# Token-mixing layers: Fourier, differential attention, gated recurrences and an MLP

A Trainium2 kernel in raw Bass, and a series of changes to it. Each change is traced through the code, then its result is given.

Each engine runs its own program, and the programs meet through counting semaphores and, for PE, ACT and DVE, at `rendezvous`. SP loads weight units into two slots of `Wraw`; ACT copies each into `Whi`, Pool subtracts to form `Wlo`, and PE multiplies into the PSUM regions `acc(0)` and `acc(1)`, which ACT or DVE evacuates. The counts `lo_ready`, `hi_ready`, `w_loaded`, `w_free`, `acc_ready` and `acc_free` order this pipeline over all phases. Attention runs on two slots of `qs`, `prob` and `probT`, with scores in the low PSUM banks and transposes in banks 6 and 7. On ACT, DVE and Pool, conflicting accesses of one engine to the same buffer are ordered by `drain()` or by a wait that returns through another engine.

## The inputs

The reference program's inputs, by name, type and shape:

~~~text
x: float32 [1, 1024, 1024]
c: float32 [1, 1024]
ctx: float32 [1, 256, 1024]
c_ctx: float32 [1024]
norm_g: float32 [2, 1024]
ada_w: float32 [2, 1024, 3072]
ada_b: float32 [2, 3072]
even_w_in: float32 [1, 1024, 3072]
even_q_norm: float32 [1, 64]
even_k_norm: float32 [1, 64]
even_lambda_q1: float32 [1, 64]
even_lambda_k1: float32 [1, 64]
even_lambda_q2: float32 [1, 64]
even_lambda_k2: float32 [1, 64]
even_subln: float32 [1, 128]
even_w_out: float32 [1, 1024, 1024]
odd_w_in: float32 [1, 1024, 4096]
odd_conv_w: float32 [1, 3, 1024]
odd_w_out: float32 [1, 1024, 1024]
lb_logits_2: float32 [1, 1024]
norm_mix_2: float32 [1, 1024]
w_in_2: float32 [1, 1024, 8192]
conv_w_2: float32 [1, 4, 1024]
conv_b_2: float32 [1, 1024]
w_r_2: float32 [1, 4, 256, 256]
b_r_2: float32 [1, 1024]
w_i_2: float32 [1, 4, 256, 256]
b_i_2: float32 [1, 1024]
lam_2: float32 [1, 1024]
hg_norm_2: float32 [1, 128]
w_out_2: float32 [1, 1024, 1024]
norm_mlp_2: float32 [1, 1024]
w_up_2: float32 [1, 1024, 4096]
w_down_2: float32 [1, 4096, 1024]
norm_final_2: float32 [1024]
~~~

## The kernel

This version passes the check below. Parts that the changes do not touch are left out, as marked.

~~~python
import concourse.bass as bass
from concourse import mybir
import numpy as np
F32 = mybir.dt.float32
F32R = mybir.dt.float32r
I32 = mybir.dt.int32
ALU = mybir.AluOpType
ACT = mybir.ActivationFunctionType
AX = mybir.AxisListType
P = 128
D = 1024
N = 1024
NC = 256
NK = NC + N
KT = D // P
NT = N // P
GRID_W = 64
GROUPS = 4
HEADS = 4
DH = 64
HG_HEADS = 8
LEVELS = 7
EPS = 1e-6
LAM_INIT = 0.8 - 0.6 * float(np.exp(-0.3 * 0))
SCALE = DH ** -0.5
F_MIN = 1e-30
RG_C = 8.0
# ... lines 28 to 33 left out
HALF_ROWS = ("even_q_norm", "even_k_norm")
LAMBDAS = ("even_lambda_q1", "even_lambda_k1", "even_lambda_q2", "even_lambda_k2")
def columns_of(params):
    at, out = 0, {}
    for name, rows in params:
        out[name] = at
        at += rows
    return out, at
COL1, N1 = columns_of(PARAMS1)
COL2, N2 = columns_of(PARAMS2)
PHASES = [("four", 4), ("q", 4), ("k", 4), ("v", 4), ("g", 8), ("eo", 8), ("oi", 32), ("oo", 8),
          ("rg", 32), ("hg", 40), ("ho", 8), ("mlp", 64)]
BASE = {}
# ... lines 47 to 50 left out
UNITS = _at
def shape_tables():
# ... lines 53 to 71 left out
    for lev in range(LEVELS):
        L = 1 << lev
# ... lines 74 to 80 left out
def build(nc, I, out_dram, x_scratch):
    names = {}
    def sem(name):
        if name not in names:
            names[name] = nc.alloc_semaphore(name)
        return names[name]
    base = 16512
    def at(name, offset, shape, dt=F32):
        return nc.alloc_sbuf_tensor_at(name, [P] + list(shape), dt, offset=base + offset)
    KB = 1024
# ... lines 91 to 101 left out
    M = at("M", c0 + 2560, [48, 2])
# ... lines 103 to 108 left out
    ZERO = Dv[:, 24:32]
    LB = Dv[:, 32:40]
    OMLB = Dv[:, 40:48]
    SPL = Dv[:, 48:56]
    EPSC = Dv[:, 56:57]
    NLAM = Dv[:, 57:58]
    SUBG = Dv[:, 58:59]
    NSPL = Dv[:, 64:72]
# ... lines 117 to 119 left out
    Y = at("Y", y0, [KT, N])
    X = at("X", x0, [KT, N])
# ... lines 122 to 131 left out
    AB = at("AB", x0, [NT, GROUPS, 2, P])
# ... lines 133 to 182 left out
    PS = nc.alloc_psum_tensor("PS", [P, 4096], F32)
    def acc(s):
        return PS[:, s * 1024:(s + 1) * 1024]
    def bank(b, n=512, off=0):
        return PS[:, b * 512 + off:b * 512 + off + n]
    w_loaded = [sem("w_loaded0"), sem("w_loaded1")]
# ... lines 189 to 193 left out
    def got(eng, i, n, b):
        eng.wait_ge(acc_ready, i * n + (b + 1))
    NORM = {"nx": 0, "nc": 1, "n1": 2, "n2": 3, "n3": 4, "n4": 5}
    SPLIT = {"eo": 0, "oo": 1, "ho": 2, "mlp": 3}
    def evacuated(eng, i, n, b):
        eng.wait_ge(acc_free[b % 2], i * (n // 2) + (b // 2 + 2))
    phase_end = sem("phase_end")
    met = {"pe": 0, "act": 0, "dve": 0}
    def rendezvous(name, eng):
        met[name] += 1
        eng.drain().then_inc(phase_end, 1)
        eng.wait_ge(phase_end, 3 * met[name])
    nW = I
    def mat(ap):
        return ap.rearrange("(k p) m -> p k m", p=P)
    w_in0 = mat(nW["even_w_in"][0])
    odd_in = mat(nW["odd_w_in"][0])
    w_in2 = mat(nW["w_in_2"][0])
    squares = {"eo": mat(nW["even_w_out"][0]), "oo": mat(nW["odd_w_out"][0]), "ho": mat(nW["w_out_2"][0])}
    w_up = mat(nW["w_up_2"][0])
    w_down = nW["w_down_2"][0].rearrange("(c k p) m -> p c k m", p=P, k=KT)
    w_r = nW["w_r_2"][0].rearrange("b (k p) m -> p b k m", p=P)
    w_i = nW["w_i_2"][0].rearrange("b (k p) m -> p b k m", p=P)
    ada = nW["ada_w"].rearrange("l (k p) m -> p l k m", p=P)
    def sp_program(sp):
        def unit_from(u, slot, dst, src):
            need = sp.snap(u + 1)
            sp.wait_ge(sem("rows_cleared"), 1)
            sp.wait_ge(lo_ready, need)
            sp.dma_start(dst, src).then_inc(w_loaded[slot], 16)
        def units(phase, n_iter, cols, m):
            n = len(cols)
            with sp.Fori(1, n_iter + 1) as i:
                for j, (off, step) in enumerate(cols):
                    col = sp.snap(i * step + (off - step))
                    unit_from(i * n + (BASE[phase] + j - n), j % 2, Wraw[:, j % 2, :, :], m[:, :, bass.ds(col, P)])
        sp.dma_start(basic[:, :], nW["basic"]).then_inc(sem("const_loaded"), 16)
        sp.wait_ge(sem("rows_cleared"), 1)
        for r, params in enumerate((PARAMS1, PARAMS2)):
            a = 0
            for name, cnt in params:
                src = nW[name]
                width = 64 if name in HALF_ROWS or name in LAMBDAS else 128
                if len(src.shape) > 1:
                    src = src.rearrange("a b c -> (a b c)" if len(src.shape) == 3 else "a b -> (a b)")
# ... lines 239 to 244 left out
        for t in range(NT + 2):
            sp.wait_ge(sem("xs_free"), t + 1)
            sp.dma_start(xs[:, t % 2, :], xr[:, t, :] if t < NT else cr[:, t - NT, :]).then_inc(sem(f"xs_loaded{t % 2}"), 16)
            if t < 4:
                sp.dma_start(adaW[:, t, :, :], ada[:, 0, :, t * 256:(t + 1) * 256]).then_inc(sem(f"ada_loaded{t}"), 16)
        with sp.Fori(1, 6) as i:
            layer = sp.snap(i // 3)
            for s in range(4):
                col = sp.snap((i % 3) * 1024 + s * 256)
                sp.wait_ge(sem("rows_cleared"), 1)
                sp.wait_ge(sem("ada_free"), i * 4 + (s + 1))
                sp.dma_start(adaW[:, s, :, :], ada[:, bass.ds(layer, 1), :, bass.ds(col, 256)].rearrange(
                    "p l k m -> p (l k) m")).then_inc(sem(f"ada_loaded{s}"), 16)
        units("four", 2, [(0, 256), (128, 256)], w_in0)
        units("q", 2, [(512, 256), (640, 256)], w_in0)
        units("k", 2, [(1024, 256), (1152, 256)], w_in0)
        units("v", 2, [(1536, 256), (1664, 256)], w_in0)
        units("g", 4, [(2048, 256), (2176, 256)], w_in0)
        units("eo", 4, [(0, 256), (128, 256)], squares["eo"])
        units("oi", 8, [(1024, 128), (2048, 128), (3072, 128), (0, 128)], odd_in)
        units("oo", 4, [(0, 256), (128, 256)], squares["oo"])
        with sp.Fori(0, 4) as i:
            for j, off in enumerate([0, 128, 1024, 1152, None, None, 6144, 6272]):
                u = i * 8 + (BASE["rg"] + j)
                if off is None:
                    blk = sp.snap(i * 1)
                    m = (w_r, w_i)[j - 4]
                    unit_from(u, j % 2, Wraw[:, j % 2, 0:4, :].rearrange("p (k m) c -> p k (m c)", k=2),
                              m[:, bass.ds(blk, 1), :, :].rearrange("p b k m -> p (b k) m"))
                else:
                    col = sp.snap(i * 256 + off)
                    unit_from(u, j % 2, Wraw[:, j % 2, :, :], w_in2[:, :, bass.ds(col, P)])
        with sp.Fori(0, 4) as i:
            for j in range(10):
                col = sp.snap(i * 256 + ((2048, 3072, 4096, 5120, 7168)[j % 5] + 128 * (j // 5)))
                unit_from(i * 10 + (BASE["hg"] + j), j % 2, Wraw[:, j % 2, :, :], w_in2[:, :, bass.ds(col, P)])
        units("ho", 4, [(0, 256), (128, 256)], squares["ho"])
# ... lines 282 to 296 left out
    def pool_program(pool):
        def split(u, slot, tiles=KT):
            pool.wait_ge(hi_ready, u + 1)
            pool.tensor_tensor(Wlo[:, slot, 0:tiles, :], Wraw[:, slot, 0:tiles, :],
                               Whi[:, slot, 0:tiles, :].bitcast(F32), ALU.subtract).then_inc(lo_ready, 1)
        def splits(a, b):
            with pool.Fori(0, (b - a) // 2) as i:
                for s in range(2):
                    split(i * 2 + (a + s), (a + s) % 2)
        pool.sem_inc(lo_ready, 2)
        splits(0, BASE["eo"])
        pool.wait_ge(phase_end, 2 * 3)
        pool.memset(qs[:, :, :, :], 0.0)
        pool.drain()
        with pool.Fori(0, 16) as j:
            for s in range(2):
                h, c = pool.snap(j // 4), pool.snap((j % 4) * 256 + s * 128)
                pool.wait_ge(sem("qs_free"), j * 2 + (s + 1))
                for m in range(2):
                    r = slice(64 * m, 64 * m + 64)
                    pool.tensor_copy(qs[r, s, m, :].rearrange("p (a n) -> p a n", a=1), qT[r, bass.ds(h, 1), bass.ds(c, P)]).then_inc(sem("qs_ready"), 1)
                    pool.drain()
        splits(BASE["eo"], BASE["rg"])
        with pool.Fori(0, 4) as i:
            for j in range(8):
                split(i * 8 + (BASE["rg"] + j), j % 2, 4 if j in (4, 5) else KT)
        splits(BASE["hg"], UNITS)
    gate = lambda l: 24 * l + 16
    COPY, IDN, SQRT, SQUARE = ACT.Copy, ACT.Identity, ACT.Sqrt, ACT.Square
    def act_program(act):
        def split(u, slot, load, tiles=KT):
            act.wait_ge(w_loaded[slot], load)
            act.wait_ge(w_free, u + 1)
            act.activation(Whi[:, slot, 0:tiles, :], Wraw[:, slot, 0:tiles, :], COPY).then_inc(hi_ready, 1)
        def split_next(i, n, b, tiles=KT):
            b += 1
            if b < UNITS:
                split(i * n + b, b % 2, i * (8 * n) + 16 * (b // 2 + 1), tiles)
        def norm(tag, src, n, tiles_hi, shift, b0, after=None):
            if after:
                act.wait_ge(sem("x_final"), SPLIT[after] + 1)
            for k in range(KT):
                act.wait_ge(sem("sq_free"), KT * NORM[tag] + k + 1)
                act.activation(sq2[:, k % 2, 0:n] if tag == "n4" else sq[:, k % 2, 0:n], src[:, k, 0:n], SQUARE).then_inc(sem("sq_ready"), 1)
            act.wait_ge(sem("ssq_ready"), NORM[tag] + 1)
            act.activation(Rn[:, 0:n], bank(b0, n), SQRT, bias=EPSC, scale=1.0 / D).then_inc(sem("rms_root"), 1)
            if tiles_hi is None:
                return
            for k in range(KT):
                act.wait_ge(sem("scaled"), KT * NORM[tag] + k + 1)
                act.activation(tiles_hi[:, k, 0:n], tn[:, k % 2, 0:n], IDN, bias=shift(k)).then_inc(sem("norm_hi"), 1)
        def split_y(tag):
            for k in range(KT):
                act.activation(Hh[:, k, :], Y[:, k, :], COPY).then_inc(sem("y_hi"), 1)
        act.wait_ge(sem("p1_ready"), 1)
        act.activation(cs[:, :, 0], P1[:, COL1["c"]:COL1["c"] + 8], ACT.Silu).then_inc(sem("cs_ready"), 1)
        act.activation(cs[:, :, 1], P1[:, COL1["c_ctx"]:COL1["c_ctx"] + 8], ACT.Silu).then_inc(sem("cs_ready"), 1)
        act.wait_ge(sem("lb_shifted"), 1)
        act.activation(small[:, 0:8], small[:, 0:8], ACT.Exp).then_inc(sem("lb_exp"), 1)
        act.wait_ge(sem("lam_abs"), 1)
        act.activation(small[:, 32:40], small[:, 24:32], ACT.Exp, scale=-1.0).then_inc(sem("lam_exp"), 1)
        for t in range(NT + 2):
            act.wait_ge(sem("xt_ready"), t + 1)
            dst = X[:, :, t * P:(t + 1) * P] if t < NT else Xc[:, :, (t - NT) * P:(t - NT + 1) * P]
            act.activation(dst, acc(t % 2).rearrange("p (k n) -> p k n", k=KT), COPY).then_inc(sem("xt_free"), 1)
        act.drain()
        act.dma_start(x_scratch, X[:, :, :].rearrange("p k n -> p (k n)")).then_inc(sem("x_saved"), 16)
        act.wait_ge(sem("lamsum"), 1)
        act.activation(small[:, 8:10], bank(7, 2), ACT.Exp).then_inc(sem("lamexp"), 1)
        norm("nx", X, N, Hh, lambda k: M[:, k, 0:1], 4)
        norm("nc", Xc, NC, Hch, lambda k: M[:, k, 1:2], 6)
        act.dma_start(chan[:, :], nW["chan_dft"]).then_inc(sem("chan_loaded"), 16)
        split(0, 0, 16)
        rendezvous("act", act)
        with act.Fori(0, 2) as i:
            for s in range(2):
                split_next(i, 2, BASE["four"] + s)
                act.wait_ge(acc_ready, i * 2 + (s + 1))
                act.wait_ge(sem("uf_free"), i * 2 + (s + 1))
                act.activation(uf[:, s, :], acc(s), COPY).then_inc(acc_free[s], 1)
        tok = nW["token_dft"].rearrange("c (k p) n -> p c k n", p=P)
        with act.Fori(0, 2) as j:
            for q in range(16):
                col = act.snap(j * 512)
                act.wait_ge(sem("piece_free"), j * 16 + (q + 1))
                act.dma_start(piece[:, q % 8, :], tok[:, q % 2, q // 2, bass.ds(col, 512)]).then_inc(sem(f"piece_loaded{q % 8}"), 16)
        act.wait_ge(sem("fourier_free"), 3)
        act.dma_start(rope[:, :, :], nW["rope"].rearrange("p (a n) -> p a n", a=2)).then_inc(sem("rope_loaded"), 16)
        for ph, n in (("q", N), ("k", NK)):
            with act.Fori(0, 2) as i:
                for s in range(2):
# ... lines 388 to 390 left out
                    if ph == "k":
                        act.wait_ge(sem("ctx_ready"), i * 2 + (s + 1))
                        act.activation(qsq[:, N:NK], bank(6, NC), SQUARE)
                    act.drain().then_inc(sem("qsq_ready"), 1)
                    act.wait_ge(sem("qssq"), i * 2 + ((0 if ph == "q" else 4) + s + 1))
# ... lines 396 to 423 left out
        def exps(i, s):
            act.wait_ge(sem("prob_free"), i + (s + 1))
            for m in range(2):
                act.wait_ge(sem("negmax"), i * 2 + (2 * s + m + 1))
                act.activation(prob[:, s, m, :], PS[:, 1536 * m:1536 * m + NK], ACT.Exp, bias=acol[:, s, 2 + m:3 + m],
                               scale=SCALE, accum_out=acol[:, s, 4 + m:5 + m]).then_inc(sem("exp_ready"), 1)
        def back(i, s):
            for g in range(3):
                n = 4 if g < 2 else 2
                act.wait_ge(sem("pt_psum"), i * 3 + (3 * s + g + 1))
                if g == 0:
                    act.wait_ge(sem("probT_free"), i + (s + 1))
                act.activation(probT[:, s, 4 * g:4 * g + n, :], bank(6 + g % 2, n * P).rearrange("p (t n) -> p t n", n=P),
                               COPY).then_inc(sem("pt_ready"), 1)
            act.wait_ge(sem("o_psum"), i + (s + 1))
            act.activation(obig[:, i + s, :], bank(7, P), IDN,
                           scale=acol[:, s, 6:7]).then_inc(sem("o_ready"), 1)
        exps(0, 0)
        with act.Fori(0, 15) as j:
# ... lines 443 to 477 left out
        with act.Fori(0, 4) as i:
# ... lines 479 to 491 left out
            split_next(i, 8, b + 4, 4)
            got(act, i, 8, b + 4)
            act.activation(ra[:, 1, :], bank(4, N), ACT.Sigmoid, bias=P2[:, bass.ds(i * 2 + (COL2["b_r_2"] + 1), 1)]).then_inc(sem("rg_psum_read"), 1)
            act.activation(ra[:, 0, :], acc(0), ACT.Sigmoid, bias=P2[:, bass.ds(i * 2 + COL2["b_r_2"], 1)]).then_inc(acc_free[0], 1)
            split_next(i, 8, b + 5)
            got(act, i, 8, b + 5)
            act.activation(Y[:, i * 2 + 1, :], bank(6, N), ACT.Sigmoid, bias=P2[:, bass.ds(i * 2 + (COL2["b_i_2"] + 1), 1)]).then_inc(sem("rg_psum_read"), 1)
            act.activation(Y[:, i * 2, :], acc(1), ACT.Sigmoid, bias=P2[:, bass.ds(i * 2 + COL2["b_i_2"], 1)]).then_inc(acc_free[1], 1)
            for m in range(2):
                act.drain()
                act.wait_ge(sem("ru_free"), i * 2 + (m + 1))
                act.activation(ru[:, :], ra[:, m, :], ACT.Tanh, scale=NSPL[:, bass.ds(i * 2 + m, 1)])
                act.drain()
                act.activation(ra[:, m, :], ra[:, m, :], ACT.Exp, scale=SPL[:, bass.ds(i * 2 + m, 1)]).then_inc(sem("a_ready"), 1)
                act.wait_ge(sem("w_ready"), i * 2 + (m + 1))
                act.activation(ru[:, :], xp[:, 3:3 + N], SQRT).then_inc(sem("root_ready"), 1)
            for m in range(2):
                split_next(i, 8, b + 6 + m)
                got(act, i, 8, b + 6 + m)
                act.wait_ge(sem("scan_done"), i * 2 + (2 + m + 1))
                act.activation(ra[:, m, :], acc(m), ACT.Sigmoid).then_inc(acc_free[m], 1)
        act.dma_start(mk[:, :, :].rearrange("p a b -> p (a b)"), nW["masks"]).then_inc(sem("mk_loaded"), 16)
        rendezvous("act", act)
        with act.Fori(0, 4) as i:
# ... lines 516 to 549 left out
        def mlp_chunk(c, last):
            for k in range(8):
                split_next(c, 16, BASE["mlp"] + k)
                got(act, c, 16, BASE["mlp"] + k)
                act.wait_ge(sem("ut_free"), c * 8 + (k + 1))
                act.activation(ut[:, k % 2, :], acc(k % 2), ACT.Relu).then_inc(acc_free[k % 2], 1)
                act.wait_ge(sem("usq_ready"), c * 8 + (k + 1))
                act.activation(Uh[:, k, :], sq2[:, k % 2, :], COPY).then_inc(sem("uh_ready"), 1)
            for k in range(8):
                if not (last and k == 7):
                    split_next(c, 16, BASE["mlp"] + 8 + k)
# ... lines 561 to 569 left out
    def dve_program(dve):
        stt, tt, ts = dve.scalar_tensor_tensor, dve.tensor_tensor, dve.tensor_scalar
        def norm(tag, src, n, hi, lo, gain, shift):
            dve.wait_ge(sem("rms_root"), NORM[tag] + 1)
            dve.reciprocal(Rn[:, 0:n], Rn[:, 0:n])
            dve.drain()
            for k in range(KT + 1):
                if k < KT:
                    dst = tn[:, k % 2, 0:n] if hi is not None else src[:, k, 0:n]
                    dve.drain()
                    stt(dst, src[:, k, 0:n], gain(k), Rn[:, 0:n], ALU.mult, ALU.mult).then_inc(sem("scaled"), 1)
                if k > 0 and hi is not None:
                    j = k - 1
                    dve.drain()
                    dve.wait_ge(sem("norm_hi"), KT * NORM[tag] + j + 1)
                    stt(lo[:, j, 0:n], tn[:, j % 2, 0:n], shift(j), hi[:, j, 0:n].bitcast(F32), ALU.add,
                        ALU.subtract).then_inc(sem("norm_lo"), 1)
        def split_y(tag):
            for k in range(KT):
                dve.wait_ge(sem("y_hi"), KT * SPLIT[tag] + k + 1)
                tt(Hl[:, k, :], Y[:, k, :], Hh[:, k, :].bitcast(F32), ALU.subtract).then_inc(sem("y_lo"), 1)
        def residual(tag, layer):
            with dve.Fori(0, 4) as i:
                for s in range(2):
                    got(dve, i, 2, BASE[tag] + s)
                    k = i * 2 + s
                    if layer is None:
                        tt(X[:, k, :], X[:, k, :], acc(s), ALU.add).then_inc(acc_free[s], 1)
                    else:
                        stt(X[:, k, :], acc(s), M[:, i * 2 + (gate(layer) + s), 0:1], X[:, k, :], ALU.mult,
                            ALU.add).then_inc(acc_free[s], 1)
            dve.drain().then_inc(sem("x_final"), 1)
        for name, n in (("m_ready", 4), ("ab_ready", 1), ("fourier_free", 1), ("qR_free", 1), ("ctx_free", 1),
                        ("v_out", 1), ("sg_free", 2), ("oT_free", 2), ("cgs_free", 1), ("osg_free", 1),
                        ("scan_done", 2), ("ru_free", 1), ("head_done", 1), ("ut_free", 2)):
            dve.sem_inc(sem(name), n)
        dve.memset(rows[:, :, :], 0.0).then_inc(sem("rows_cleared"), 1)
        dve.memset(ZERO, 0.0)
        dve.memset(EPSC, EPS)
# ... lines 609 to 656 left out
        with dve.Fori(0, 6) as i:
            for s in range(4):
                dve.wait_ge(sem("ada_psum"), i * 4 + (s + 1))
                k = i * 8 + 2 * s
                bias = P1[:, bass.ds(k + COL1["ada_b"], 2)].rearrange("p (a b) -> p a b", b=1).to_broadcast([P, 2, 2])
                tt(M[:, bass.ds(k, 2), :], bank(4 + s, 4, 256).rearrange("p (a b) -> p a b", b=2), bias, ALU.add).then_inc(sem("m_ready"), 1)
        dve.drain()
        for dst, l, c in ((A0, 0, 0), (A0c, 0, 1), (A1, 1, 0)):
# ... lines 665 to 680 left out
        for j in range(2):
            dve.wait_ge(sem("fourier_psum"), j + 1)
            dve.tensor_copy(Y[:, 0:4, j * 512:(j + 1) * 512], PS[:, 0:2048].rearrange("p (g n) -> p g n", g=4)).then_inc(sem("fourier_free"), 1)
        dve.wait_ge(sem("rope_loaded"), 16)
        for ph, n, dst, off in (("q", N, qT, 0), ("k", NK, kT, NC)):
            g = P1[:, COL1[f"even_{ph}_norm"]:COL1[f"even_{ph}_norm"] + 1]
            with dve.Fori(0, 2) as i:
                for s in range(2):
# ... lines 689 to 692 left out
                    if ph == "k":
                        stt(kT[:, i * 2 + s, 0:NC], bank(6, NC), g, qR[:, N:NK], ALU.mult, ALU.mult).then_inc(sem("ctx_free"), 1)
                    dve.drain().then_inc(sem("qR_free"), 1)
                    dve.stream_shuffle(qzs[:, :], qz[:, :], SWAP16)
# ... lines 697 to 714 left out
        def front(i, s):
            for m in range(2):
                dve.wait_ge(sem("s_psum"), i * 2 + (2 * s + m + 1))
                dve.reduce_max(acol[:, s, m:m + 1], PS[:, 1536 * m:1536 * m + NK], AX.X)
                dve.drain()
                ts(acol[:, s, 2 + m:3 + m], acol[:, s, m:m + 1], -SCALE, None, ALU.mult).then_inc(sem("negmax"), 1)
        def combine(i, s):
            dve.wait_ge(sem("exp_ready"), i * 2 + (2 * s + 2))
            dve.reciprocal(acol[:, s, 6:8], acol[:, s, 4:6])
            dve.drain()
            stt(acol[:, s, 8:9], acol[:, s, 4:5], acol[:, s, 7:8], NLAM, ALU.mult, ALU.mult)
            dve.drain()
            stt(prob[:, s, 0, :], prob[:, s, 1, :], acol[:, s, 8:9], prob[:, s, 0, :], ALU.mult, ALU.add).then_inc(sem("weights_ready"), 1)
        front(0, 0)
        combine(0, 0)
# ... lines 730 to 734 left out
        combine(30, 1)
        dve.wait_ge(sem("o_ready"), 32)
        for q in range(4):
            o8 = obig[:, 8 * q:8 * q + 8, :]
# ... lines 739 to 782 left out
        residual("oo", 1)
        norm("n2", X, N, Hh, Hl, lambda k: P1[:, COL1["norm_mix_2"] + k:COL1["norm_mix_2"] + k + 1], lambda k: ZERO[:, 0:1])
        rendezvous("dve", dve)
        dve.memset(xp[:, :], 0.0)
        dve.drain().then_inc(sem("xp_free"), 1)
        with dve.Fori(0, 4) as i:
            b = BASE["rg"]
            for m in range(2):
                w = [P2[:, bass.ds(i * 2 + (COL2["conv_w_2"] + 8 * t + m), 1)] for t in range(4)]
                cb = P2[:, bass.ds(i * 2 + (COL2["conv_b_2"] + m), 1)]
                evacuated(dve, i, 8, b + m)
                ts(xc[:, m, :], xp[:, 3:3 + N], w[3], cb, ALU.mult, ALU.add)
                for t in (2, 1, 0):
                    dve.drain()
                    ins = stt(xc[:, m, :], xp[:, t:t + N], w[t], xc[:, m, :], ALU.mult, ALU.add)
                ins.then_inc(sem("xc_ready"), 1)
                if m == 0:
                    dve.drain().then_inc(sem("xp_free"), 1)
                dve.wait_ge(sem("xch_ready"), i * 2 + (m + 1))
                tt(xcl[:, m, :], xc[:, m, :], xch[:, m, :].bitcast(F32), ALU.subtract).then_inc(sem("xcl_ready"), 1)
            for m in range(2):
                dve.drain()
                evacuated(dve, i, 8, b + 5)
                yf = Y[:, i * 2 + m, :]
                tmp = xp[:, 3:3 + N]
                dve.wait_ge(sem("a_ready"), i * 2 + (m + 1))
                tt(tmp, ra[:, m, :], ra[:, m, :], ALU.mult)
                tt(yf, yf, xc[:, m, :], ALU.mult)
                dve.drain()
                stt(tmp, tmp, 1.0, ru[:, :], ALU.add, ALU.mult).then_inc(sem("w_ready"), 1)
                dve.wait_ge(sem("root_ready"), i * 2 + (m + 1))
                tt(yf, yf, ru[:, :], ALU.mult).then_inc(sem("ru_free"), 1)
                dve.drain()
                dve.tensor_tensor_scan(tmp, ra[:, m, :], yf, 0.0, ALU.mult, ALU.add)
                dve.drain()
                tt(yf, tmp, gel[:, m, :], ALU.mult).then_inc(sem("scan_done"), 1)
            dve.drain().then_inc(sem("xp_free"), 1)
            for m in range(2):
                evacuated(dve, i, 8, b + 6 + m)
                tt(Y[:, i * 2 + m, :], Y[:, i * 2 + m, :], ra[:, m, :], ALU.mult)
            dve.drain()
        rendezvous("dve", dve)
        dve.wait_ge(sem("mk_loaded"), 16)
        with dve.Fori(0, 4) as i:
            for s in range(2):
                b = BASE["hg"] + 5 * s
                hd = i * 2 + s
                omlb, lb = OMLB[:, bass.ds(hd, 1)], LB[:, bass.ds(hd, 1)]
                dve.memset(hR[:, :], 1.0)
                evacuated(dve, i, 10, b + 1)
                ts(hF[:, :], hF[:, :], omlb, lb, ALU.mult, ALU.add)
                ts(hk[:, :], hk[:, :], omlb, None, ALU.mult).then_inc(sem("hk_ready"), 1)
# ... lines 835 to 839 left out
                for lev in range(LEVELS):
                    L = 1 << lev
                    v = lambda x: x.rearrange("p (b two l) -> p b two l", two=2, l=L)
                    F4, R4, Z4 = v(hF[:, :]), v(hR[:, :]), v(hZ[:, lev % 2, :])
                    dve.drain()
                    dve.wait_ge(sem("z_free"), i * 14 + (7 * s + lev + 1))
                    tt(Z4[:, :, 1, :], v(hq[:, :])[:, :, 1, :], F4[:, :, 1, :], ALU.mult)
                    tt(Z4[:, :, 0, :], v(hk[:, :])[:, :, 0, :], R4[:, :, 0, :], ALU.mult).then_inc(sem("z_ready"), 1)
                    dve.drain()
                    nb = N // (2 * L)
                    tt(R4[:, :, 0, :], R4[:, :, 0, :], F4[:, :, 1, L - 1:L].to_broadcast([P, nb, L]), ALU.mult)
                    dve.drain()
                    tt(F4[:, :, 1, :], F4[:, :, 1, :], F4[:, :, 0, L - 1:L].to_broadcast([P, nb, L]), ALU.mult)
                    dve.wait_ge(sem("mk_loaded"), 16)
                    dve.wait_ge(sem("level_psum"), i * 14 + (7 * s + lev + 1))
                    dve.copy_predicated(hP[:, :].rearrange("p (c b two l) -> p c b two l", c=8, two=2, l=L)[:, :, :, 1, :],
                                        mk[:, lev:lev + 1, :].to_broadcast([P, 8, 64]).rearrange("p c (b l) -> p c b l", l=L),
                                        bank(4 + lev % 2).rearrange("p (c b l) -> p c b l", c=8, l=L)).then_inc(sem("level_read"), 1)
                dve.drain().then_inc(sem("scores_ready"), 1)
                tt(hk[:, :], hk[:, :], hR[:, :], ALU.mult).then_inc(sem("kend_ready"), 1)
                tt(hq[:, :], hq[:, :], hF[:, :], ALU.mult)
                dve.drain()
                for c in range(1, 8):
                    dve.wait_ge(sem("kv_psum"), hd + 1)
# ... lines 864 to 871 left out
                dve.reciprocal(hF[:, :], hF[:, :])
                evacuated(dve, i, 10, b + 4)
                tt(hm[:, :], hm[:, :], hg[:, :], ALU.mult)
                dve.drain()
# ... lines 876 to 901 left out
    def pe_program(pe):
        mm = pe.matmul
        def products(i, n, b, rhs, start=0, kt=KT, first=False):
            hi, lo = rhs
            slot = b % 2
            pe.wait_ge(lo_ready, i * n + (b + 3))
            pe.wait_ge(acc_free[slot], i * (n // 2) + (b // 2 + 1))
            for h in range(2):
# ... lines 910 to 918 left out
        def released(ins=None):
            pe.drain().then_inc(w_free, 1)
        def unit(i, n, b, rhs=(Hh, Hl), first=False):
            products(i, n, b, rhs, first=first)
            released()
        def norm_sum(tag, n, b0, ring=None):
            ring = sq if ring is None else ring
            for k in range(KT):
                pe.wait_ge(sem("sq_ready"), KT * NORM[tag] + k + 1)
                for c in range(0, n, 512):
                    w = min(512, n - c)
                    mm(PS[:, b0 * 512 + c:b0 * 512 + c + w], ones, ring[:, k % 2, c:c + w], start=(k == 0), stop=(k == KT - 1))
                pe.drain().then_inc(sem("sq_free"), 1)
            pe.drain().then_inc(sem("ssq_ready"), 1)
# ... lines 933 to 940 left out
        pe.wait_ge(sem("params_loaded"), 16 * n_params)
        pe.transpose(bank(6, N1), rows[0:N1, 0, :], ident[0:N1, 0:N1])
        pe.transpose(bank(6, N2, 128), rows[0:N2, 1, :], ident[0:N2, 0:N2]).then_inc(sem("p_psum"), 1)
        for t in range(NT + 2):
            pe.wait_ge(sem(f"xs_loaded{t % 2}"), 16 * (t // 2 + 1))
            pe.wait_ge(sem("xt_free"), t + 1)
            for k in range(KT):
                ins = pe.transpose(acc(t % 2)[:, k * P:(k + 1) * P], xs[:, t % 2, k * P:(k + 1) * P], ident)
            ins.then_inc(sem("xt_ready"), 1)
            pe.drain().then_inc(sem("xs_free"), 1)
        pe.wait_ge(sem("cs_ready"), 2)
        with pe.Fori(0, 6) as i:
            for s in range(4):
                pe.wait_ge(sem(f"ada_loaded{s}"), i * 16 + 16)
                pe.wait_ge(sem("m_ready"), i * 4 + (s + 1))
                for m in range(2):
                    for k in range(KT):
                        ins = mm(bank(4 + s, 2, 256 + 2 * m), adaW[:, s, k, m * P:(m + 1) * P], cs[:, k, :], start=(k == 0), stop=(k == KT - 1))
                ins.then_inc(sem("ada_psum"), 1)
                pe.drain().then_inc(sem("ada_free"), 1)
        pe.wait_ge(sem("m_ready"), 24 + 4)
        pe.wait_ge(sem("lamprod"), 1)
        mm(bank(7, 2), ones[0:64, :], small[0:64, 16:18], start=True, stop=True).then_inc(sem("lamsum"), 1)
        norm_sum("nx", N, 4)
        norm_sum("nc", NC, 6)
        rendezvous("pe", pe)
        pe.wait_ge(sem("chan_loaded"), 16)
        def chan_dft(i, s):
            pe.wait_ge(acc_free[s], i * 1 + 2)
            pe.wait_ge(sem("ab_ready"), i * 2 + (s + 1))
            for t in range(NT):
                ins = mm(bank(4 + t // 2, 256, (t % 2) * 256), uf[:, s, t * P:(t + 1) * P], chan[:, :], start=True, stop=True)
            ins.then_inc(sem("chan_psum"), 1)
            pe.drain().then_inc(sem("uf_free"), 1)
# ... lines 975 to 979 left out
        with pe.Fori(0, 2) as j:
            for q in range(16):
# ... lines 982 to 984 left out
                for g in range(GROUPS):
                    ins = mm(bank(g), AB[:, q // 2, g, q % 2, :], piece[:, q % 8, :], start=(q == 0), stop=(q == 15))
                if q == 15:
                    ins.then_inc(sem("fourier_psum"), 1)
                pe.drain().then_inc(sem("piece_free"), 1)
        pe.wait_ge(sem("fourier_free"), 3)
        for ph in ("q", "k", "v"):
            with pe.Fori(0, 2) as i:
                for s in range(2):
# ... lines 994 to 1010 left out
                    else:
                        evacuated(pe, i, 2, b)
                        pe.wait_ge(sem("v_out"), i * 2 + (s + 1))
                        for t in range(10):
                            out = bank(4 + t // 4, P, (t % 4) * P) if t < 8 else bank(7, P, (t - 8) * P)
                            ins = pe.transpose(out, qsq[:, t * P:(t + 1) * P], ident)
                        ins.then_inc(sem("v_psum"), 1)
                        pe.drain().then_inc(sem("vfm_free"), 1)
# ... lines 1019 to 1022 left out
        def scores(i, s):
            h = pe.snap(i // 8)
            pe.wait_ge(sem("qs_ready"), i * 2 + (2 * s + 2))
            for m in range(2):
                if not (isinstance(i, int) and i == 0 and s == 0):
                    pe.wait_ge(sem("exp_ready"), i * 2 + (2 * s + m - 1))
                for c in range(0, NK, 512):
                    w = min(512, NK - c)
                    ins = mm(PS[:, 1536 * m + c:1536 * m + c + w].rearrange("p (a n) -> p a n", a=1), qs[:, s, m, :],
                             kT[:, bass.ds(h, 1), c:c + w], start=True, stop=True)
                ins.then_inc(sem("s_psum"), 1)
            pe.drain().then_inc(sem("qs_free"), 1)
        def outputs(i, s):
            hc = pe.snap((i // 8) * P)
            pe.wait_ge(sem("weights_ready"), i + (s + 1))
            for g in range(3):
                first = isinstance(i, int) and i == 0 and s == 0
                if g == 1 and not first:
                    pe.wait_ge(sem("o_ready"), i + s)
                elif g == 2 or not first:
                    pe.wait_ge(sem("pt_ready"), i * 3 + (3 * s + g // 2))
                for t in range(4 * g, min(4 * g + 4, 10)):
                    ins = pe.transpose(bank(6 + g % 2, P, (t % 4) * P), prob[:, s, 0, t * P:(t + 1) * P], ident)
                ins.then_inc(sem("pt_psum"), 1)
            pe.drain().then_inc(sem("prob_free"), 1)
            pe.wait_ge(sem("pt_ready"), i * 3 + (3 * s + 3))
            for t in range(10):
                ins = mm(bank(7, P), probT[:, s, t, :], vT[:, t, bass.ds(hc, P)], start=(t == 0), stop=(t == 9))
            ins.then_inc(sem("o_psum"), 1)
            pe.drain().then_inc(sem("probT_free"), 1)
        scores(0, 0)
        scores(0, 1)
        outputs(0, 0)
        with pe.Fori(1, 16) as j:
            scores(j * 2, 0)
            outputs(j * 2 - 2, 1)
            scores(j * 2, 1)
            outputs(j * 2, 0)
        outputs(30, 1)
        for b in range(8):
            pe.wait_ge(sem("osc_ready"), b + 1)
            pe.wait_ge(sem("oT_free"), b + 1)
            for t in range(4):
                ins = pe.transpose(bank(6 + b % 2, P, t * P), osc[:, b % 2, t, :], ident)
            ins.then_inc(sem("oT_psum"), 1)
            pe.drain().then_inc(sem("osc_free"), 1)
        rendezvous("pe", pe)
        def dense(ph, tag, norm_tag):
            pe.wait_ge(sem("y_lo"), KT * (SPLIT[ph] + 1))
            with pe.Fori(0, 4) as i:
                for s in range(2):
                    unit(i, 2, BASE[ph] + s)
            norm_sum(norm_tag, N, 4)
# ... lines 1076 to 1083 left out
        with pe.Fori(0, 4) as i:
            b = BASE["rg"]
            for j in range(8):
# ... lines 1087 to 1089 left out
                slot = j % 2
                pe.wait_ge(lo_ready, i * 8 + (b + j + 3))
                pe.wait_ge(acc_free[slot], i * 4 + ((b + j) // 2 + 1))
                if j == 4:
# ... lines 1094 to 1106 left out
        with pe.Fori(0, 4) as i:
            for s in range(2):
# ... lines 1109 to 1123 left out
                def level(lev):
                    L = 1 << lev
                    pe.wait_ge(sem("z_ready"), i * 14 + (7 * s + lev + 1))
                    if lev < 2:
                        pe.wait_ge(sem("diag_read"), hd + 1)
                    else:
                        pe.wait_ge(sem("level_read"), i * 14 + (7 * s + lev - 1))
                    for c in range(8):
                        z = hZ[:, lev % 2, c * P:(c + 1) * P]
                        right = z.rearrange("p (b two l) -> p b two l", two=2, l=L)[:, :, 1, :]
                        ins = mm(bank(4 + lev % 2, 64, c * 64).rearrange("p (b l) -> p b l", l=L), z, right, start=True, stop=True)
                    ins.then_inc(sem("level_psum"), 1)
                    pe.drain().then_inc(sem("z_free"), 1)
                level(0)
# ... lines 1138 to 1167 left out
        with pe.Fori(0, 4) as c:
            for j in range(8):
                unit(c, 16, BASE["mlp"] + j)
            for j in range(8):
                unit(c, 16, BASE["mlp"] + 8 + j, (Uh, Ul),
                     first=(lambda k: pe.wait_ge(sem("ul_ready"), c * 8 + (k + 1))) if j == 0 else False)
        norm_sum("n4", N, 4, sq2)
        pe.wait_ge(sem("scaled"), KT * (NORM["n4"] + 1))
# ... lines 1176 to 1187 left out
_TABLES = ("basic", "chan_dft", "token_dft", "rope", "masks")
_INS = ["x", "ctx", "ada_w", "even_w_in", "even_w_out", "odd_w_in", "odd_w_out", "w_in_2", "w_r_2", "w_i_2",
        "w_out_2", "w_up_2", "w_down_2"] + [n for n, _ in PARAMS1] + [n for n, _ in PARAMS2]
def kernel(**inputs):
# ... lines 1192 to 1197 left out
    for name, a in named.items():
        a = np.ascontiguousarray(a)
        arrays[f"in_{name}"] = a
        aps[name] = nc.dram_tensor(f"in_{name}", a.shape, mybir.dt.from_np(a.dtype), kind="ExternalInput").ap()
    out = nc.dram_tensor("out", (1, N, D), F32, kind="ExternalOutput").ap()
    x_scratch = nc.dram_tensor("x_scratch", (P, KT * N), F32).ap()
# ... lines 1204 to 1207 left out
~~~

## The check

Each version is built for the chip and then run in the instruction-level simulator with its race detector on. The run must end, and the outputs must be finite and agree with the reference within bounds. A version can fail by a data race (a PSUM bank conflict among them), a semaphore race, a deadlock, NaN or inf, wrong values, a read of memory that it has not written, or a refusal by the build. The simulator fills memory that was never written with NaN and refuses most reads of bytes that still belong to an earlier tile.

## Change 1, to the kernel above

~~~diff
--- before.py
+++ after.py
@@ -217,16 +217,15 @@
     ada = nW["ada_w"].rearrange("l (k p) m -> p l k m", p=P)
     def sp_program(sp):
         def unit_from(u, slot, dst, src):
-            need = sp.snap(u + 1)
             sp.wait_ge(sem("rows_cleared"), 1)
-            sp.wait_ge(lo_ready, need)
+            sp.wait_ge(lo_ready, u + 1)
             sp.dma_start(dst, src).then_inc(w_loaded[slot], 16)
         def units(phase, n_iter, cols, m):
             n = len(cols)
-            with sp.Fori(1, n_iter + 1) as i:
+            with sp.Fori(0, n_iter) as i:
                 for j, (off, step) in enumerate(cols):
-                    col = sp.snap(i * step + (off - step))
-                    unit_from(i * n + (BASE[phase] + j - n), j % 2, Wraw[:, j % 2, :, :], m[:, :, bass.ds(col, P)])
+                    col = sp.snap(i * step + off)
+                    unit_from(i * n + (BASE[phase] + j), j % 2, Wraw[:, j % 2, :, :], m[:, :, bass.ds(col, P)])
         sp.dma_start(basic[:, :], nW["basic"]).then_inc(sem("const_loaded"), 16)
         sp.wait_ge(sem("rows_cleared"), 1)
         for r, params in enumerate((PARAMS1, PARAMS2)):
@@ -315,7 +314,6 @@
                 for m in range(2):
                     r = slice(64 * m, 64 * m + 64)
                     pool.tensor_copy(qs[r, s, m, :].rearrange("p (a n) -> p a n", a=1), qT[r, bass.ds(h, 1), bass.ds(c, P)]).then_inc(sem("qs_ready"), 1)
-                    pool.drain()
         splits(BASE["eo"], BASE["rg"])
         with pool.Fori(0, 4) as i:
             for j in range(8):
@@ -498,7 +496,6 @@
             act.activation(Y[:, i * 2 + 1, :], bank(6, N), ACT.Sigmoid, bias=P2[:, bass.ds(i * 2 + (COL2["b_i_2"] + 1), 1)]).then_inc(sem("rg_psum_read"), 1)
             act.activation(Y[:, i * 2, :], acc(1), ACT.Sigmoid, bias=P2[:, bass.ds(i * 2 + COL2["b_i_2"], 1)]).then_inc(acc_free[1], 1)
             for m in range(2):
-                act.drain()
                 act.wait_ge(sem("ru_free"), i * 2 + (m + 1))
                 act.activation(ru[:, :], ra[:, m, :], ACT.Tanh, scale=NSPL[:, bass.ds(i * 2 + m, 1)])
                 act.drain()
~~~

The change starts the weight-load loops of `units` at 0 without `need`, and removes a `pool.drain()` after the `qs` copies and the `act.drain()` before the `Tanh` activation. Two things are to be checked: whether both halves of `qs` are complete when `qs_ready` lets `scores` read them, and whether the Sigmoid writes to `ra[:, m, :]` are complete when `Tanh` reads them.

`scores` waits for `qs_ready` at `i * 2 + (2 * s + 2)`, 2 for the first tile, and the `pool.tensor_copy` line adds 1 per completed copy, twice per slot. Both halves of `qs` are complete for PE. On ACT, the Sigmoid into `ra[:, 0, :]` and the `Tanh` reading it have no drain or completion wait between them, a fault of the `rg` phase.

Attention runs before that phase. Its last copy, with `m = 1`, covers partitions 64 to 127. After it Pool meets only `pool.wait_ge(hi_ready, u + 1)` before the full-width subtract of `splits(BASE["eo"], BASE["rg"])`, and `hi_ready` counts ACT's weight copies, not copies of `qs`.

The Trainium skill ("GPSIMD Engine Reference") states that a core starts the next instruction once its own share is done. Core 0 takes the copy's first 16 partitions, 64 to 79. In the subtract these belong to core 4, which can read them while core 0 still reads them. With the drain gone, nothing orders the two cores.

Verdict: it fails with a data race.

Result: the version failed with a data race.

~~~text
RaceCondition: Serialization hazard (Pool instruction with Q7 core 0 reading SBUF partitions 64-79 then Pool instruction with Q7 core 4 reading SBUF partitions 64-79): the earlier instruction is Pool instruction #105 and engine Pool is only synchronized with Pool instructions through #101 when the current instruction issues; two Q7 cores both reading, or both writing, the same 16 SBUF partitions at the same time can corrupt data and hang the Pool engine (seen on trn2 hardware). Make the Pool engine wait for the earlier instruction's completion before it issues the current one.
Earlier instruction:
I-919 :  PL TensorCopy out=[dt.float32@qs_86_set+33152:[[512, 64], [1, 128]]] in=[dt.float32@qT_76_set:R[Pool_tmp_924][[4096, 64], [1, 128]]]  update:S[qs_ready]++1
Current instruction:
[cut]
~~~

## Change 2, to the kernel above

~~~diff
--- before.py
+++ after.py
@@ -217,16 +217,14 @@
     ada = nW["ada_w"].rearrange("l (k p) m -> p l k m", p=P)
     def sp_program(sp):
         def unit_from(u, slot, dst, src):
-            need = sp.snap(u + 1)
-            sp.wait_ge(sem("rows_cleared"), 1)
-            sp.wait_ge(lo_ready, need)
+            sp.wait_ge(lo_ready, u + 1)
             sp.dma_start(dst, src).then_inc(w_loaded[slot], 16)
         def units(phase, n_iter, cols, m):
             n = len(cols)
-            with sp.Fori(1, n_iter + 1) as i:
+            with sp.Fori(0, n_iter) as i:
                 for j, (off, step) in enumerate(cols):
-                    col = sp.snap(i * step + (off - step))
-                    unit_from(i * n + (BASE[phase] + j - n), j % 2, Wraw[:, j % 2, :, :], m[:, :, bass.ds(col, P)])
+                    col = sp.snap(i * step + off)
+                    unit_from(i * n + (BASE[phase] + j), j % 2, Wraw[:, j % 2, :, :], m[:, :, bass.ds(col, P)])
         sp.dma_start(basic[:, :], nW["basic"]).then_inc(sem("const_loaded"), 16)
         sp.wait_ge(sem("rows_cleared"), 1)
         for r, params in enumerate((PARAMS1, PARAMS2)):
@@ -251,7 +249,6 @@
             layer = sp.snap(i // 3)
             for s in range(4):
                 col = sp.snap((i % 3) * 1024 + s * 256)
-                sp.wait_ge(sem("rows_cleared"), 1)
                 sp.wait_ge(sem("ada_free"), i * 4 + (s + 1))
                 sp.dma_start(adaW[:, s, :, :], ada[:, bass.ds(layer, 1), :, bass.ds(col, 256)].rearrange(
                     "p l k m -> p (l k) m")).then_inc(sem(f"ada_loaded{s}"), 16)
~~~

The change starts the loops of `units` at 0, drops the `need` snapshot, and removes the `rows_cleared` waits from `unit_from` and the `adaW` reload loop. Two things are to be checked: whether the rebased loops give each load the right `lo_ready` count and column, and whether the loads into `Wraw` and `adaW` remain ordered after every access they must follow.

For `four`, `n` is 2 and there are two trips. The new index `i * n + (BASE[phase] + j)` gives `BASE` plus 0, 1, 2, 3 and `i * step + off` gives columns 0, 128, 256, 384. The old loop, with `i` at 1 and 2 and `- n` and `- step` in its terms, gave the same numbers. The wait at `u + 1` is the value that `need` held.

`rows_cleared` is raised once, by the `rows` memset, and SP waits for it before the parameter loads, ahead of both loops; a count used only with `wait_ge` stays met. For `Wraw`, `pool.sem_inc(lo_ready, 2)` gives two credits and each split adds 1, so `u + 1` means units 0 to `u - 2` are split. Unit `u - 2` used the same slot, and its split had waited on `hi_ready`, raised by ACT's read of that slot. Each `adaW` reload keeps its `ada_free` wait, raised by `pe.drain()` after the matmuls that read the slot. The order is intact.

Verdict: it passes the check.

Result: the version passed the check.

## Change 3, on top of change 2

~~~diff
--- before.py
+++ after.py
@@ -217,7 +217,9 @@
     ada = nW["ada_w"].rearrange("l (k p) m -> p l k m", p=P)
     def sp_program(sp):
         def unit_from(u, slot, dst, src):
-            sp.wait_ge(lo_ready, u + 1)
+            need = sp.snap(u + 1)
+            sp.wait_ge(sem("rows_cleared"), 1)
+            sp.wait_ge(lo_ready, need)
             sp.dma_start(dst, src).then_inc(w_loaded[slot], 16)
         def units(phase, n_iter, cols, m):
             n = len(cols)
@@ -249,6 +251,7 @@
             layer = sp.snap(i // 3)
             for s in range(4):
                 col = sp.snap((i % 3) * 1024 + s * 256)
+                sp.wait_ge(sem("rows_cleared"), 1)
                 sp.wait_ge(sem("ada_free"), i * 4 + (s + 1))
                 sp.dma_start(adaW[:, s, :, :], ada[:, bass.ds(layer, 1), :, bass.ds(col, 256)].rearrange(
                     "p l k m -> p (l k) m")).then_inc(sem(f"ada_loaded{s}"), 16)
@@ -803,6 +806,7 @@
                 yf = Y[:, i * 2 + m, :]
                 tmp = xp[:, 3:3 + N]
                 dve.wait_ge(sem("a_ready"), i * 2 + (m + 1))
+                dve.drain()
                 tt(tmp, ra[:, m, :], ra[:, m, :], ALU.mult)
                 tt(yf, yf, xc[:, m, :], ALU.mult)
                 dve.drain()
@@ -847,7 +851,6 @@
                     tt(R4[:, :, 0, :], R4[:, :, 0, :], F4[:, :, 1, L - 1:L].to_broadcast([P, nb, L]), ALU.mult)
                     dve.drain()
                     tt(F4[:, :, 1, :], F4[:, :, 1, :], F4[:, :, 0, L - 1:L].to_broadcast([P, nb, L]), ALU.mult)
-                    dve.wait_ge(sem("mk_loaded"), 16)
                     dve.wait_ge(sem("level_psum"), i * 14 + (7 * s + lev + 1))
                     dve.copy_predicated(hP[:, :].rearrange("p (c b two l) -> p c b two l", c=8, two=2, l=L)[:, :, :, 1, :],
                                         mk[:, lev:lev + 1, :].to_broadcast([P, 8, 64]).rearrange("p c (b l) -> p c b l", l=L),
~~~

The change restores `need` and the `rows_cleared` waits on the sync queue, adds a `dve.drain()` after the `a_ready` wait, and removes the `mk_loaded` wait inside the level loop. Two things are to be checked: whether `mk` has fully landed before every `copy_predicated` that reads it, and whether `need` equals `u + 1` at each `lo_ready` wait.

`mk` is written once, by `act.dma_start(mk[:, :, :].rearrange("p a b -> p (a b)"), nW["masks"])`, which adds 16 to `mk_loaded`; the full 16 means that the whole transfer has landed. DVE waits for 16 right after `rendezvous("dve", dve)` and before `with dve.Fori(0, 4) as i:`. No later load of `mk` exists to wait for, and the count does not fall. All 4 x 2 x 7 = 56 executions of `copy_predicated` follow that wait on the DVE queue, so the wait inside the level loop repeated a condition already met. The `level_psum` wait, which guards the PSUM operand, stays.

`unit_from` computes `need = sp.snap(u + 1)` from its own argument and uses it two lines later, before any other unit's index is formed. In `units("four", ...)` the trips `i` = 0, 1 with `j` = 0, 1 give `u` as `BASE` plus 0 to 3 and `need` one more each time. The wait on `rows_cleared` between them passes at 1, already reached before the parameter loads. The added `dve.drain()` only delays DVE, and every count is as before.

Verdict: it passes the check.

Result: the version passed the check.

## Change 4, on top of change 3

~~~diff
--- before.py
+++ after.py
@@ -806,7 +806,6 @@
                 yf = Y[:, i * 2 + m, :]
                 tmp = xp[:, 3:3 + N]
                 dve.wait_ge(sem("a_ready"), i * 2 + (m + 1))
-                dve.drain()
                 tt(tmp, ra[:, m, :], ra[:, m, :], ALU.mult)
                 tt(yf, yf, xc[:, m, :], ALU.mult)
                 dve.drain()
@@ -852,6 +851,7 @@
                     dve.drain()
                     tt(F4[:, :, 1, :], F4[:, :, 1, :], F4[:, :, 0, L - 1:L].to_broadcast([P, nb, L]), ALU.mult)
                     dve.wait_ge(sem("level_psum"), i * 14 + (7 * s + lev + 1))
+                    dve.wait_ge(sem("mk_loaded"), 16)
                     dve.copy_predicated(hP[:, :].rearrange("p (c b two l) -> p c b two l", c=8, two=2, l=L)[:, :, :, 1, :],
                                         mk[:, lev:lev + 1, :].to_broadcast([P, 8, 64]).rearrange("p c (b l) -> p c b l", l=L),
                                         bank(4 + lev % 2).rearrange("p (c b l) -> p c b l", c=8, l=L)).then_inc(sem("level_read"), 1)
@@ -958,9 +958,9 @@
                         ins = mm(bank(4 + s, 2, 256 + 2 * m), adaW[:, s, k, m * P:(m + 1) * P], cs[:, k, :], start=(k == 0), stop=(k == KT - 1))
                 ins.then_inc(sem("ada_psum"), 1)
                 pe.drain().then_inc(sem("ada_free"), 1)
-        pe.wait_ge(sem("m_ready"), 24 + 4)
         pe.wait_ge(sem("lamprod"), 1)
         mm(bank(7, 2), ones[0:64, :], small[0:64, 16:18], start=True, stop=True).then_inc(sem("lamsum"), 1)
+        pe.wait_ge(sem("m_ready"), 24 + 4)
         norm_sum("nx", N, 4)
         norm_sum("nc", NC, 6)
         rendezvous("pe", pe)
~~~

The change removes the `dve.drain()` after the `a_ready` wait, adds an `mk_loaded` wait after `level_psum`, and moves the `m_ready` wait below the `lamsum` matmul. Two things are to be checked: whether earlier vector accesses to `xp` are finished when `tmp` is overwritten, and whether vector reads of the `ada_psum` results in bank 7 are finished when the matmul writes `bank(7, 2)`.

Each pass of the scan loop still opens with `dve.drain()`, and only the `evacuated` and `a_ready` waits stand between it and `tt(tmp, ra[:, m, :], ra[:, m, :], ALU.mult)`. The convolution's reads of `xp`, and for `m = 1` the previous scan and product on `tmp`, are over by then; ACT's `SQRT` read was awaited through `root_ready`. This place holds.

The `ada_psum` result for `s = 3` lies in bank 7, columns 256 to 259. `m_ready` starts at 4 and gains 1 per DVE read, 24 in all. PE's last wait in the loop, at `i = 5`, `s = 3`, asks for 24, which is 20 reads. The four reads of the last trip are covered by `pe.wait_ge(sem("m_ready"), 24 + 4)`, now placed after `mm(bank(7, 2), ...)`. `lamprod` at 1 stands for the products in `small`, not for a read of PSUM.

PE therefore writes columns 0 and 1 of bank 7 unordered with DVE's last read there. The Trainium skill ("PSUM — Partial Sum Buffer") calls this a collision even on disjoint columns.

Verdict: it fails with a data race.

Result: the version failed with a data race.

~~~text
PsumBankConflict: PSUM bank conflict (core 0): DVE READ(PS) and the earlier PE WRITE(PS) both use PSUM bank 7, partitions 0-31, and nothing orders them: the earlier instruction is PE instruction #467 and engine DVE is only synchronized with PE instructions through #466. Two engines may not access one 2048-byte PSUM bank within the same 32-partition quadrant at the same time, reads included and whether or not their bytes overlap (here partitions 0-127 on PE and 0-127 on DVE): the bank is one single-ported RAM per partition and the hardware does not arbitrate. On trn2 the NEFF runs to completion and NRT reports TRAINIUM_NC_ERROR_TYPE_PSUM_COLLISION (NRT_EXEC_COMPLETED_WITH_ERR, code 1004), a colliding read can return corrupted data and a colliding Activation or DVE write is mostly dropped; measured for every pairing of a PE write, an Activation read or write and a DVE read or write in one block, clean across quadrants and across banks. Order the two with a semaphore wait, or put them on different banks. (neuron-cc's scheduler fences such pairs, in a pass concourse does not run; Tile serializes the accesses to each PSUM bank.)
[cut]
~~~

## Change 5, on top of change 2

~~~diff
--- before.py
+++ after.py
@@ -217,6 +217,7 @@
     ada = nW["ada_w"].rearrange("l (k p) m -> p l k m", p=P)
     def sp_program(sp):
         def unit_from(u, slot, dst, src):
+            sp.wait_ge(sem("rows_cleared"), 1)
             sp.wait_ge(lo_ready, u + 1)
             sp.dma_start(dst, src).then_inc(w_loaded[slot], 16)
         def units(phase, n_iter, cols, m):
@@ -249,6 +250,7 @@
             layer = sp.snap(i // 3)
             for s in range(4):
                 col = sp.snap((i % 3) * 1024 + s * 256)
+                sp.wait_ge(sem("rows_cleared"), 1)
                 sp.wait_ge(sem("ada_free"), i * 4 + (s + 1))
                 sp.dma_start(adaW[:, s, :, :], ada[:, bass.ds(layer, 1), :, bass.ds(col, 256)].rearrange(
                     "p l k m -> p (l k) m")).then_inc(sem(f"ada_loaded{s}"), 16)
@@ -495,7 +497,6 @@
             act.activation(Y[:, i * 2 + 1, :], bank(6, N), ACT.Sigmoid, bias=P2[:, bass.ds(i * 2 + (COL2["b_i_2"] + 1), 1)]).then_inc(sem("rg_psum_read"), 1)
             act.activation(Y[:, i * 2, :], acc(1), ACT.Sigmoid, bias=P2[:, bass.ds(i * 2 + COL2["b_i_2"], 1)]).then_inc(acc_free[1], 1)
             for m in range(2):
-                act.drain()
                 act.wait_ge(sem("ru_free"), i * 2 + (m + 1))
                 act.activation(ru[:, :], ra[:, m, :], ACT.Tanh, scale=NSPL[:, bass.ds(i * 2 + m, 1)])
                 act.drain()
~~~

The change puts the `rows_cleared` waits back into `unit_from` and the `adaW` reload loop, and removes the `act.drain()` that opens each pass before the `Tanh` activation. Two things are to be checked: whether the Sigmoid results in `ra[:, m, :]` are written before `Tanh` reads them, and whether `ru_free` orders the `Tanh` write of `ru` after all earlier uses of it.

ACT's Sigmoid from `acc(0)` writes `ra[:, 0, :]` and raises `acc_free[0]`. ACT then issues the `split_next` copy, waits in `got(act, i, 8, b + 5)`, and issues two Sigmoids into `Y`. That `got` follows PE's product in slot 1, which waited on `acc_free[1]`, so it carries no completion of the `ra[:, 0, :]` write. The next wait, `ru_free` at 1 in the first pass, is met by DVE's opening `sem_inc`. `Tanh` then reads `ra[:, 0, :]` with only queue order behind it, and the Trainium skill ("VectorE: DVE Perf Modes") reports that a same-engine read after write needs a semaphore, with a ScalarE case among the stale reads. Three activations of 1024 columns lie between, so a stale read on a chip is unlikely; the check's rule is what breaks.

`ru_free` starts at 1 and gains 1 after `tt(yf, yf, ru[:, :], ALU.mult)`. Pass `i * 2 + m` waits for one more than its index, so every earlier pass has finished with `ru`. That reuse is ordered; the read of `ra` is the race.

Verdict: it fails with a data race.

Result: the version failed with a data race.

~~~text
RaceCondition: Single-core race (core 0)
READ(ra_102) without proper synchronization with prior op WRITE(ra_102) which is Activation instruction #474, but this READ is only synchronized with Activation instructions through #472.
Prior Instruction I-1902 : ACT Activation out=[dt.float32@ra_102_set:[[2048, 128], [1, 1024]]] in=[dt.float32@PS_set:[[4096, 128], [1, 1024]], dt.float32@P2_56_set:R[Activation_tmp_1900][[128, 128], [1, 1]], 1, 0] func=ActivationFunctionType.Sigmoid  update:S[acc_free0]++1
Current Instruction I-1944 : ACT Activation out=[dt.float32@ru_103_set:[[1024, 128], [1, 1024]]] in=[dt.float32@ra_102_set:[[2048, 128], [1, 1024]], 0, dt.float32@Dv_58_set:R[Activation_tmp_1942][[96, 128], [1, 1]], 0] func=ActivationFunctionType.Tanh 
~~~

## Change 6, on top of change 3

~~~diff
--- before.py
+++ after.py
@@ -800,13 +800,12 @@
                     dve.drain().then_inc(sem("xp_free"), 1)
                 dve.wait_ge(sem("xch_ready"), i * 2 + (m + 1))
                 tt(xcl[:, m, :], xc[:, m, :], xch[:, m, :].bitcast(F32), ALU.subtract).then_inc(sem("xcl_ready"), 1)
+            evacuated(dve, i, 8, b + 5)
             for m in range(2):
-                dve.drain()
-                evacuated(dve, i, 8, b + 5)
                 yf = Y[:, i * 2 + m, :]
                 tmp = xp[:, 3:3 + N]
+                dve.drain()
                 dve.wait_ge(sem("a_ready"), i * 2 + (m + 1))
-                dve.drain()
                 tt(tmp, ra[:, m, :], ra[:, m, :], ALU.mult)
                 tt(yf, yf, xc[:, m, :], ALU.mult)
                 dve.drain()
@@ -852,6 +851,7 @@
                     dve.drain()
                     tt(F4[:, :, 1, :], F4[:, :, 1, :], F4[:, :, 0, L - 1:L].to_broadcast([P, nb, L]), ALU.mult)
                     dve.wait_ge(sem("level_psum"), i * 14 + (7 * s + lev + 1))
+                    dve.wait_ge(sem("mk_loaded"), 16)
                     dve.copy_predicated(hP[:, :].rearrange("p (c b two l) -> p c b two l", c=8, two=2, l=L)[:, :, :, 1, :],
                                         mk[:, lev:lev + 1, :].to_broadcast([P, 8, 64]).rearrange("p c (b l) -> p c b l", l=L),
                                         bank(4 + lev % 2).rearrange("p (c b l) -> p c b l", c=8, l=L)).then_inc(sem("level_read"), 1)
~~~

The change hoists the `evacuated` wait out of the scan loop, leaves one `dve.drain()` before the `a_ready` wait, and adds an `mk_loaded` wait after `level_psum`. Two things are to be checked: whether the single `evacuated` wait covers the Sigmoid writes to `Y` for both values of `m`, and whether the remaining drain orders each overwrite of `tmp` after earlier accesses to `xp`.

`evacuated(dve, i, 8, b + 5)` waits for `acc_free[1]` at `i * 4 + ((b + 5) // 2 + 2)`, a value without `m`. ACT raises it with the Sigmoid into `Y[:, i * 2, :]`, issued after the one into `Y[:, i * 2 + 1, :]`. A count once reached stays reached, so one wait serves both passes. Each pass also waits for `a_ready` before it touches `yf`, and ACT raises that by an Exp behind `act.drain()` lines that follow both Sigmoids. Both `Y` writes are finished.

In each pass `dve.drain()` is now followed only by the `a_ready` wait and then `tt(tmp, ra[:, m, :], ra[:, m, :], ALU.mult)`. For `m = 0` the drain finishes the convolution's reads of `xp`. For `m = 1` it finishes the scan's write of `tmp` and the read in `tt(yf, tmp, gel[:, m, :], ALU.mult)`; ACT's `SQRT` read of `xp` was awaited through `root_ready`. No DVE access to `xp` lies between drain and overwrite, so the second drain had nothing left to order. The added `mk_loaded` wait meets a count already at 16.

Verdict: it passes the check.

Result: the version passed the check.

## Change 7, on top of change 3

~~~diff
--- before.py
+++ after.py
@@ -315,7 +315,6 @@
                 for m in range(2):
                     r = slice(64 * m, 64 * m + 64)
                     pool.tensor_copy(qs[r, s, m, :].rearrange("p (a n) -> p a n", a=1), qT[r, bass.ds(h, 1), bass.ds(c, P)]).then_inc(sem("qs_ready"), 1)
-                    pool.drain()
         splits(BASE["eo"], BASE["rg"])
         with pool.Fori(0, 4) as i:
             for j in range(8):
@@ -348,6 +347,7 @@
         def split_y(tag):
             for k in range(KT):
                 act.activation(Hh[:, k, :], Y[:, k, :], COPY).then_inc(sem("y_hi"), 1)
+        split(0, 0, 16)
         act.wait_ge(sem("p1_ready"), 1)
         act.activation(cs[:, :, 0], P1[:, COL1["c"]:COL1["c"] + 8], ACT.Silu).then_inc(sem("cs_ready"), 1)
         act.activation(cs[:, :, 1], P1[:, COL1["c_ctx"]:COL1["c_ctx"] + 8], ACT.Silu).then_inc(sem("cs_ready"), 1)
@@ -361,12 +361,11 @@
             act.activation(dst, acc(t % 2).rearrange("p (k n) -> p k n", k=KT), COPY).then_inc(sem("xt_free"), 1)
         act.drain()
         act.dma_start(x_scratch, X[:, :, :].rearrange("p k n -> p (k n)")).then_inc(sem("x_saved"), 16)
+        norm("nx", X, N, Hh, lambda k: M[:, k, 0:1], 4)
+        norm("nc", Xc, NC, Hch, lambda k: M[:, k, 1:2], 6)
         act.wait_ge(sem("lamsum"), 1)
         act.activation(small[:, 8:10], bank(7, 2), ACT.Exp).then_inc(sem("lamexp"), 1)
-        norm("nx", X, N, Hh, lambda k: M[:, k, 0:1], 4)
-        norm("nc", Xc, NC, Hch, lambda k: M[:, k, 1:2], 6)
         act.dma_start(chan[:, :], nW["chan_dft"]).then_inc(sem("chan_loaded"), 16)
-        split(0, 0, 16)
         rendezvous("act", act)
         with act.Fori(0, 2) as i:
             for s in range(2):
@@ -806,7 +805,6 @@
                 yf = Y[:, i * 2 + m, :]
                 tmp = xp[:, 3:3 + N]
                 dve.wait_ge(sem("a_ready"), i * 2 + (m + 1))
-                dve.drain()
                 tt(tmp, ra[:, m, :], ra[:, m, :], ALU.mult)
                 tt(yf, yf, xc[:, m, :], ALU.mult)
                 dve.drain()
@@ -851,6 +849,7 @@
                     tt(R4[:, :, 0, :], R4[:, :, 0, :], F4[:, :, 1, L - 1:L].to_broadcast([P, nb, L]), ALU.mult)
                     dve.drain()
                     tt(F4[:, :, 1, :], F4[:, :, 1, :], F4[:, :, 0, L - 1:L].to_broadcast([P, nb, L]), ALU.mult)
+                    dve.wait_ge(sem("mk_loaded"), 16)
                     dve.wait_ge(sem("level_psum"), i * 14 + (7 * s + lev + 1))
                     dve.copy_predicated(hP[:, :].rearrange("p (c b two l) -> p c b two l", c=8, two=2, l=L)[:, :, :, 1, :],
                                         mk[:, lev:lev + 1, :].to_broadcast([P, 8, 64]).rearrange("p c (b l) -> p c b l", l=L),
~~~

The change removes a `pool.drain()` and a `dve.drain()`, adds an `mk_loaded` wait, moves `split(0, 0, 16)` to the start of `act_program`, and moves the `lamsum` exponential after both norms. Two things are to be checked: whether `w_loaded[0]` can reach 16 before ACT does any later work, and whether the vector work those norms need can proceed before `lamexp` is raised.

SP first raises `w_loaded[0]` to 16 in `units("four", ...)`, behind its ten-tile loop of `xs` loads. Load `t` waits for `xs_free` at `t + 1`, raised by PE after a tile's transposes. PE's tile `t` waits for `xt_free` at `t + 1`, raised by ACT's ten-tile copy loop. With `split(0, 0, 16)` in front, ACT's first act is to wait for `w_loaded[0]` at 16.

`acc` has two slots, so PE fills tiles 0 and 1 and stops at `t = 2`, where it needs `xt_free` at 3. The two slots of `xs` plus PE's two releases bring `xs_free` to 4; SP stops at `t = 4`, needing 5. SP never reaches the weight load, ACT never reaches the copy that would release PE, and the circle is closed.

`norm` waits for `ssq_ready` from PE and `scaled` from DVE, with `lamexp` raised afterwards, but ACT reaches neither norm. The removed `pool.drain()` leaves the last `qs` copy unordered with the next split, a second fault in attention, beyond this stop.

Verdict: it deadlocks.

Result: the version deadlocked.

~~~text
DeadlockException: Deadlock detected!
simulate(): machine quiescent with 23 timeline(s) still parked — deadlock:
  core 0 I-1006: parked on SemWait { wait: SyncWait { sync_type: semaphore, id: 100, ant_name: Some("w_loaded0"), wait_mode: sem_ge_imm, wait_value: Some(16), wait_reg: None }, receive_overhead_ns: 4 }
  core 0 I-164: parked on SemWait { wait: SyncWait { sync_type: semaphore, id: 113, ant_name: Some("xs_free"), wait_mode: sem_ge_imm, wait_value: Some(5), wait_reg: None }, receive_overhead_ns: 0 }
  core 0 I-2508: parked on SemWait { wait: SyncWait { sync_type: semaphore, id: 131, ant_name: Some("lam_exp"), wait_mode: sem_ge_imm, wait_value: Some(1), wait_reg: None }, receive_overhead_ns: 7 }
[cut]
~~~
